# A change to a kernel

A Trainium2 kernel in Tile for eight cores. Each change is traced through the code before it is run; then its result is given, and at the end why.

## The inputs

From the reference program:

~~~python
D_MODEL = 1024
BATCH = 1
SEQ = 1024
DEPTH = 1
ATT_GROUPS = ((128, 1), (512, 4), (2048, 16))
ATT_HEADS_PER_GROUP = 4
ATT_HEADS = ATT_HEADS_PER_GROUP * len(ATT_GROUPS)
ATT_HEAD_DIM = 128
ATT_BLOCK = 128
ATT_W = ATT_HEADS * ATT_HEAD_DIM
ATT_OUT_W = ATT_HEADS_PER_GROUP * ATT_HEAD_DIM
RET_HEADS = 4
RET_QK_DIM = D_MODEL // RET_HEADS
RET_V_DIM = 2 * D_MODEL // RET_HEADS
RET_QK_W = RET_HEADS * RET_QK_DIM
RET_V_W = RET_HEADS * RET_V_DIM
RET_CHUNK = 128
D_FF = 4 * D_MODEL
IN_SPLITS = (ATT_W, ATT_W, ATT_W, RET_QK_W, RET_QK_W, RET_V_W, RET_V_W, D_MODEL, D_MODEL)
IN_W = sum(IN_SPLITS)
EPS = 1e-6
kernel_name = 'hybrid_dilated_attention_retention_block'
_drawn_inputs = setup_float32
def setup_float32(seed: int = 0) -> dict:
    key = jax.random.key(0)
    ks = jax.random.split(key, 14)
    def nrm(k, shape, scale):
        return scale * jax.random.normal(k, shape, jnp.float32)
    return {
        'x': nrm(ks[0], (BATCH, SEQ, D_MODEL), 1.0),
        'norm1_g': 1.0 + nrm(ks[1], (DEPTH, D_MODEL), 0.02),
        'w_in': nrm(ks[2], (DEPTH, D_MODEL, IN_W), D_MODEL ** -0.5),
        'q_norm_g': 1.0 + nrm(ks[3], (DEPTH, ATT_HEADS, ATT_HEAD_DIM), 0.02),
        'k_norm_g': 1.0 + nrm(ks[4], (DEPTH, ATT_HEADS, ATT_HEAD_DIM), 0.02),
        'ret_gn_g': 1.0 + nrm(ks[5], (DEPTH, RET_V_W), 0.02),
        'ret_gn_b': nrm(ks[6], (DEPTH, RET_V_W), 0.02),
        'w_proj_a': nrm(ks[7], (DEPTH, ATT_OUT_W, D_MODEL), ATT_OUT_W ** -0.5),
        'w_proj_b': nrm(ks[8], (DEPTH, RET_V_W, D_MODEL), RET_V_W ** -0.5),
        'w_out': nrm(ks[9], (DEPTH, D_MODEL, D_MODEL), D_MODEL ** -0.5),
        'norm2_g': 1.0 + nrm(ks[10], (DEPTH, D_MODEL), 0.02),
        'w_up': nrm(ks[11], (DEPTH, D_MODEL, D_FF), D_MODEL ** -0.5),
        'w_down': nrm(ks[12], (DEPTH, D_FF, D_MODEL), D_FF ** -0.5),
    }
def setup_float32(seed=0):
    import zlib
    import numpy as np
    out = dict(_drawn_inputs(seed))
    spreads = {}
    factors = {'norm1_g': 3.518,
     'q_norm_g': 8.0,
     'k_norm_g': 8.0,
     'ret_gn_g': 8.0,
     'ret_gn_b': 8.0,
     'norm2_g': 11.417}
    for name, (base, spread) in spreads.items():
        noise = np.random.default_rng([zlib.crc32(name.encode()), seed]).standard_normal(out[name].shape)
        drawn = base * np.exp(spread * noise) if base else spread * noise
        out[name] = jnp.asarray(drawn.astype(out[name].dtype))
    for name, factor in factors.items():
        out[name] = (out[name] * factor).astype(out[name].dtype)
    return out
def setup_inputs():
    return {k: jnp.asarray(v).astype(jnp.bfloat16) for k, v in setup_float32(0).items()}
~~~

## The kernel

This version passes the check below. Parts that the changes do not touch are left out, as marked.

~~~python
import numpy as np
import ml_dtypes
import concourse.bass as bass
from concourse import mybir
BF = mybir.dt.bfloat16
F32 = mybir.dt.float32
ALU = mybir.AluOpType
ACT = mybir.ActivationFunctionType
EPS = 1e-6
P = 128
NEG = -1.0e30
MANUAL = {mybir.EngineType.PE}
LNEXP = "natural_log_exp_and_others"
GROUPS = [list(range(8))]
def input_shard_spec():
    return {}
def _att_bias():
    i = np.arange(128)[:, None].astype(np.float64)
    j = np.arange(128)[None, :].astype(np.float64)
    out = np.zeros((4, 128, 3, 256), np.float32)
    for p in range(4):
        for g, dil in enumerate((1, 4, 16)):
# ... lines 23 to 33 left out
def _ret_table():
    b = np.arange(128)[:, None].astype(np.float64)
    c = np.arange(1024)[None, :].astype(np.float64)
    out = np.zeros((4, 128, 1024), np.float64)
    for p in range(4):
        lg = np.log(1.0 - 2.0 ** (-5.0 - p))
        d = c - b
        out[p] = np.where(d >= 0, np.exp(lg * np.maximum(d, 0.0)), 0.0) / 16.0
    return out.astype(ml_dtypes.bfloat16)
def _consts():
    eye = np.eye(128, dtype=np.float32)
    E = np.zeros((128, 4, 224), np.float32)
    for r in range(4):
        for i in range(r, 128, 4):
            E[i, r, 96 + (i - r) // 4] = 1.0
    H = np.zeros((128, 516), np.float32)
    for l in range(128):
        H[l, 4 * l + 3] = 1.0
    return np.concatenate([eye, E.reshape(128, 896), H], axis=1).astype(ml_dtypes.bfloat16)
def kernel(tc, ins, outs):
# ... lines 54 to 60 left out
    wup_d = ins["w_up"][0].rearrange("(k p) c -> p k c", p=P)
    wdn_d = ins["w_down"][0].rearrange("(k p) c -> p k c", p=P)
# ... lines 63 to 68 left out
    vec, act, pe, pool, sp = nc.vector, nc.scalar, nc.tensor, nc.gpsimd, nc.sync
    def bank(ps, tag, dtype=F32, name=None):
        n = 512 if dtype == F32 else 1024
        return ps.tile([P, n], dtype, tag=tag, name=name or tag)
    with tc.sbuf_pool(name="base", bufs=1, side="left") as base, \
            tc.sbuf_pool(name="wlate", bufs=1, side="left") as wl:
        ident = base.tile([P, 128], BF, name="ident")
        ones = base.tile([P, 128], BF, name="ones")
        sr = base.tile([P, 16, 512], BF, name="sr")
        send = sr[:, 0:8, :]
        recv = sr[:, 8:16, :]
        gat = sr[:].rearrange("p (r a) f -> p r (a f)", a=2)
        x_own = base.tile([P, 1024], BF, name="x_own")
        xT_own = base.tile([P, 8, 128], BF, name="xT_own")
        xg_own = base.tile([P, 8, 128], BF, name="xg_own")
        rB_own = base.tile([P, 128], F32, name="rB_own")
        prow = base.tile([8, 128], BF, name="prow")
        pcol = base.tile([P, 8], F32, name="pcol")
        gBT = base.tile([P, 8, 128], BF, name="gBT")
        g2T = base.tile([P, 8, 128], BF, name="g2T")
# ... lines 89 to 93 left out
        def load_x1():
            for t in range(4, 8):
                sp.dma_start(out=xt[t], in_=x[t * P:(t + 1) * P, :])
# ... lines 97 to 99 left out
        wout = wl.tile([P, 8, 1024], BF, name="wout")
        XT = wl.tile([P, 16, 512], BF, name="XT")
        W3 = wl.tile([P, 24, 512], BF, name="W3")
        wup0 = wl.tile([P, 8, 512], BF, name="wup0")
        wup = [wup0[:], W3[:, 0:8, :], W3[:, 8:16, :], W3[:, 16:24, :], XT[:, 0:8, :], XT[:, 8:16, :]]
        xT = XT[:].rearrange("p (k a) b -> p k (a b)", a=2)
        def w3(a, b, k):
            return W3[:, a:b, :].rearrange("p a b -> p (a b)").rearrange("p (k c) -> p k c", k=k)
        def load_up(i):
            sp.dma_start(out=wup[i], in_=wup_d[:, :, i * 512:(i + 1) * 512])
        right = tc.sbuf_pool(name="wproj", bufs=1, side="right")
        wp = right.__enter__()
        wpa = wp.tile([P, 4, 1024], BF, name="wpa")
        wpb = wp.tile([P, 16, 1024], BF, name="wpb")
        wgb = wp.tile([P, 8, 1024], BF, name="wgb")
        def prefetch():
            sp.dma_start(out=wgb[:], in_=w_in[:, :, 11776:12800])
            sp.dma_start(out=wpa[:], in_=wproja)
            sp.dma_start(out=wpb[:, 0:8, :], in_=wprojb[:, 0:8, :])
            sp.dma_start(out=wpb[:, 8:16, :], in_=wprojb[:, 8:16, :])
            sp.dma_start(out=wout[:], in_=wout_d)
            load_up(0)
        lnexp_after, pre_silu = [], []
        def nosync(later, earlier):
            tc.add_manual_dep(later.ins, earlier.ins.name,
                              mybir.DependencyInfo(mybir.DependencyClass.NoSync, mybir.DependencyReason.DATA), reason="table order")
        def rsqrt(dst, src, bias=0.0):
            a = act.activation(out=dst, in_=src, func=ACT.Ln, bias=bias)
            e = act.activation(out=dst, in_=dst, func=ACT.Exp, scale=-0.5)
            pre_silu.append(e)
            for p_ in lnexp_after:
                nosync(a, p_)
        def x_prep(ps, tag, ss, t, junk):
            tp = bank(ps, tag, BF)
            for k in range(8):
                pe.transpose(tp[:, k * 128:(k + 1) * 128], xt[t][:, k * 128:(k + 1) * 128], ident[:])
            vec.tensor_tensor(out=xT[:, :, t * 128:(t + 1) * 128],
                              in0=tp[:].rearrange("p (k t) -> p k t", k=8), in1=gBT[:], op=ALU.mult)
        def x_sq(ss, t, junk):
            act.activation(out=junk, in_=xt[t], func=ACT.Square, accum_out=ss[:, t:t + 1])
        def drive(units, *steps):
            for u in units:
                u()
                for g in steps:
                    next(g, None)
        def drain(g):
            for _ in g:
                pass
        def warm(ps, tag):
            tp = bank(ps, tag)
            for k in range(32):
                pe.matmul(tp[:, 0:128], lhsT=ones[:], rhs=ones[:], start=True, stop=True)
        def g_prep(ps, tag):
            tp = bank(ps, tag, BF)
            pe.transpose(tp[:, 0:8], prow[0:8, :], ident[0:8, 0:8])
            vec.tensor_copy(out=pcol[:, 0:8], in_=tp[:, 0:8])
            vec.tensor_copy(out=gBT[:], in_=pcol[:, 0:8].unsqueeze(2).to_broadcast([P, 8, 128]))
        def own_prep(ar, ps, tag):
            tp0 = bank(ps, tag, BF)
            pe.transpose(tp0[:, 0:8], prow2[0:8, :], ident[0:8, 0:8])
            g2c = ar.tile([P, 8], F32, name="g2c")
            vec.tensor_copy(out=g2c[:], in_=tp0[:, 0:8])
            pool.tensor_copy(out=g2T[:], in_=g2c[:].unsqueeze(2).to_broadcast([P, 8, 128]))
            tp = bank(ps, tag, BF)
            for k in range(8):
                pe.transpose(tp[:, k * 128:(k + 1) * 128], x_own[:, k * 128:(k + 1) * 128], ident[:])
            vec.tensor_copy(out=xT_own[:].rearrange("p k t -> p (k t)"), in_=tp[:])
            pool.tensor_tensor(out=xg_own[:], in0=xT_own[:], in1=gBT[:], op=ALU.mult)
            so = ar.tile([P, 1], F32, name="so")
            act.activation(out=x_own[:], in_=x_own[:], func=ACT.Square, accum_out=so[:])
            mo = ar.tile([P, 1], F32, name="mo")
            vec.tensor_scalar(out=mo[:], in0=so[:], scalar1=1.0 / 1024, scalar2=EPS, op0=ALU.mult, op1=ALU.add)
            ro = ar.tile([P, 1], F32, name="ro")
            rsqrt(ro[:], mo[:])
            rb = ar.tile([P, 128], BF, name="rbo", bufs=1)
            vec.tensor_scalar(out=rb[:], in0=ones[:], scalar1=ro[:], scalar2=None, op0=ALU.mult)
            yield
            rp = bank(ps, tag)
            pe.matmul(rp[:, 0:128], lhsT=rb[:], rhs=ident[:], start=True, stop=True)
            vec.tensor_copy(out=rB_own[:], in_=rp[:, 0:128])
        prow2 = base.tile([8, 128], BF, name="prow2")
        qrow = base.tile([6, 128], BF, name="qrow")
        def common_loads():
            pool.dma_start(out=prow2[:], in_=ins["norm2_g"][0].rearrange("(k p) -> k p", p=P))
            sp.dma_start(out=x_own[:], in_=x[bass.ds(spid * P, P), :])
        def retention():
            with tc.sbuf_pool(name="ret", bufs=1, side="left") as ar, \
                    tc.sbuf_pool(name="rwork", bufs=2, side="left") as wk_, \
                    tc.psum_pool(name="rps", bufs=1) as ps:
                ss = ar.tile([P, 8], F32, name="ss")
                wq, wk, wv, wg = w3(0, 4, 8), w3(4, 8, 8), W3[:, 8:16, :], W3[:, 16:24, :]
                rt = ar.tile([P, 1024], BF, name="rt")
                gnG = ar.tile([P, 512], BF, name="gnG")
                gnB = ar.tile([P, 512], BF, name="gnB")
                sp.dma_start(out=wq, in_=w_in[:, :, bass.ds(pair * 256 + 4608, 256)])
                sp.dma_start(out=wk, in_=w_in[:, :, bass.ds(pair * 256 + 5632, 256)])
                sp.dma_start(out=wv, in_=w_in[:, :, bass.ds(pair * 512 + 6656, 512)])
# ... lines 197 to 203 left out
                qT = ar.tile([P, 2, 1024], BF, name="qT")
                kT = ar.tile([P, 2, 1024], BF, name="kT")
                v = ar.tile([P, 8, 512], BF, name="v")
                sgt = ar.tile([P, 8, 512], BF, name="sgt")
                G2 = ar.tile([P, 8, 512], BF, name="G2")
                mse = ar.tile([P, 8], F32, name="mse")
                r2 = ar.tile([P, 8], F32, name="r2")
                r1 = ar.tile([P, 8], F32, name="r1")
                epsr = ar.tile([P, 8], F32, name="epsr")
                sT = [ar.tile([P, (8 - j) * 128], BF, name=f"sT{j}") for j in range(8)]
                class PS:
                    def tile(self, shape, dtype, tag=None, name=None):
                        return ps.tile(shape, dtype, tag=tag, name=name, bufs={"tp": 2, "mm": 3, "o": 3}[tag])
# ... lines 217 to 221 left out
                def stats(h):
                    s = slice(4 * h, 4 * h + 4)
                    vec.tensor_scalar(out=mse[:, s], in0=ss[:, s], scalar1=1.0 / 1024, scalar2=EPS, op0=ALU.mult, op1=ALU.add)
                    vec.reciprocal(out=r2[:, s], in_=mse[:, s])
                    rsqrt(r1[:, s], mse[:, s])
                    vec.tensor_scalar(out=epsr[:, s], in0=mse[:, s], scalar1=EPS, scalar2=None, op0=ALU.mult)
                def proj_T(dst, w, h, d):
                    pt = bank(psx, "mm")
                    for k in range(8):
                        pe.matmul(pt[:], lhsT=w[:, k, d * 128:(d + 1) * 128], rhs=xT[:, k, h * 512:(h + 1) * 512],
                                  start=(k == 0), stop=(k == 7))
                    act.copy(out=dst[:, d, h * 512:(h + 1) * 512], in_=pt[:])
                def proj_v(t):
                    pt = bank(psx, "mm")
                    for k in range(8):
                        pe.matmul(pt[:], lhsT=xT[:, k, t * 128:(t + 1) * 128], rhs=wv[:, k, :],
                                  start=(k == 0), stop=(k == 7))
                    act.activation(out=v[:, t, :], in_=pt[:], func=ACT.Copy, scale=r2[:, t:t + 1])
                silus = []
                def proj_g(t):
                    pt = bank(psx, "mm")
                    for k in range(8):
                        pe.matmul(pt[:], lhsT=xT[:, k, t * 128:(t + 1) * 128], rhs=wg[:, k, :],
                                  start=(k == 0), stop=(k == 7))
                    sl = act.activation(out=sgt[:, t, :], in_=pt[:], func=ACT.Silu, scale=r1[:, t:t + 1])
                    silus.append(sl)
                    for p_ in pre_silu:
                        nosync(sl, p_)
                    pool.tensor_tensor(out=G2[:, t, :], in0=sgt[:, t, :], in1=gnB[:], op=ALU.mult)
                    pool.tensor_tensor(out=sgt[:, t, :], in0=sgt[:, t, :], in1=gnG[:], op=ALU.mult)
                def qk(h, j):
                    q0 = max(j, 4 * h) * 128
                    n = (h + 1) * 512 - q0
                    pt = bank(psx, "mm")
                    for d in range(2):
                        pe.matmul(pt[:, 0:n], lhsT=kT[:, d, j * 128:(j + 1) * 128], rhs=qT[:, d, q0:q0 + n],
                                  start=(d == 0), stop=(d == 1))
                    o = q0 - j * 128
                    vec.tensor_tensor(out=sT[j][:, o:o + n], in0=pt[:, 0:n], in1=rt[:, o:o + n], op=ALU.mult)
                def av(i):
                    o = bank(psx, "o")
                    for j in range(i + 1):
                        pe.matmul(o[:], lhsT=sT[j][:, (i - j) * 128:(i - j + 1) * 128], rhs=v[:, j, :],
                                  start=(j == 0), stop=(j == i))
                    st = wk_.tile([P, 6], F32, tag="st", name="st")
                    mv = wk_.tile([P, 2], F32, tag="mv", name="mv")
                    rs = wk_.tile([P, 1], F32, tag="rs", name="rs")
                    nm = wk_.tile([P, 1], F32, tag="nm", name="nm")
                    vec.bn_stats(out=st[:], in_=o[:])
                    vec.bn_aggr(out=mv[:], in_=st[:])
                    rsqrt(rs[:], mv[:, 1:2], epsr[:, i:i + 1])
                    vec.tensor_scalar(out=nm[:], in0=mv[:, 0:1], scalar1=rs[:], scalar2=-1.0, op0=ALU.mult, op1=ALU.mult)
                    nr = wk_.tile([P, 512], BF, tag="nr", name="nr")
                    act.activation(out=nr[:], in_=o[:], func=ACT.Identity, bias=nm[:], scale=rs[:])
                    t1 = wk_.tile([P, 512], BF, tag="t1", name="t1")
                    vec.tensor_tensor(out=t1[:], in0=nr[:], in1=sgt[:, i, :], op=ALU.mult)
                    t2 = wk_.tile([P, 512], BF, tag="t2", name="t2")
                    vec.tensor_tensor(out=t2[:], in0=t1[:], in1=G2[:, i, :], op=ALU.add)
                    def fin():
                        tp = bank(psx, "tp", BF)
                        for c in range(4):
                            pe.transpose(tp[:, c * 128:(c + 1) * 128], t2[:, c * 128:(c + 1) * 128], ident[:])
                        act.copy(out=send[:, i, :], in_=tp[:, 0:512])
                    return fin
                def avs(chunks):
                    f = None
                    for i in chunks:
                        n = av(i)
                        yield
                        if f:
                            f()
                        f = n
                    yield
                    f()
                def junk():
                    return wk_.tile([P, 1024], BF, tag="junk", name="junk")[:]
                def xp(t, sq=True):
                    x_prep(psx, "tp", ss, t, None)
                    if sq:
                        x_sq(ss, t, junk())
                for t in range(4):
                    xp(t)
                drive([lambda d=d: proj_T(qT, wq, 0, d) for d in range(2)])
                stats(0)
                drive([lambda d=d: proj_T(kT, wk, 0, d) for d in range(2)])
                drive([lambda t=t: (proj_v(t), xp(t + 4)) for t in range(4)])
                own = own_prep(wk_, psx, "tp")
                drive([lambda d=d: proj_T(qT, wq, 1, d) for d in range(2)], own)
                stats(1)
                for t in range(8):
                    proj_g(t)
                    if t < 4:
                        qk(0, t)
                load_up(3)
                pre = act.preload_act_table_set(LNEXP)
                for si in silus:
                    nosync(pre, si)
                lnexp_after.append(pre)
                g = avs(range(4))
                drive([lambda d=d: proj_T(kT, wk, 1, d) for d in range(2)], g)
                load_up(1)
                def v_qk(t):
                    proj_v(t)
                    qk(1, 2 * t - 8)
                    qk(1, 2 * t - 7)
                drive([lambda t=t: v_qk(t) for t in range(4, 8)], g)
                drain(g)
                load_up(2)
                drain(avs(range(4, 8)))
                lnexp_after.clear()
                sched.__exit__(None, None, None)
        def attention():
            with tc.sbuf_pool(name="att", bufs=1, side="left") as ar, \
                    tc.sbuf_pool(name="awork", bufs=2, side="left") as wk_, \
                    tc.psum_pool(name="aps", bufs=1) as ps:
                ss = ar.tile([P, 8], F32, name="ss")
                wqk = [w3(2 * n, 2 * n + 2, 8) for n in range(6)]
                wv = w3(12, 18, 8).rearrange("p k (g c) -> p k g c", g=3)
                wga = w3(18, 22, 8)
                bias = ar.tile([P, 3, 256], F32, name="bias")
                cm = ar.tile([P, 1412], BF, name="cm")
                for m, nm in ((0, "q_norm_g"), (1, "k_norm_g")):
                    sp.dma_start(out=qrow[3 * m:3 * m + 3, :],
                                 in_=ins[nm][0].rearrange("(g h) d -> g h d", h=4)[:, bass.ds(pair, 1), :].rearrange("g h d -> (g h) d"))
                for g in range(3):
                    for m in range(2):
# ... lines 348 to 356 left out
                E = cm[:, 0:896].rearrange("p (r c) -> p r c", r=4)
                H = cm[:, 896:1412]
                qT = [ar.tile([P, 1024], BF, name=f"qT{g}") for g in range(3)]
                kT = [ar.tile([P, 1024], BF, name=f"kT{g}") for g in range(3)]
                va = ar.tile([P, 8, 128], BF, name="va")
                vb = ar.tile([P, 8, 256], BF, name="vb")
                mse = ar.tile([P, 8], F32, name="mse")
                r1 = ar.tile([P, 8], F32, name="r1")
                epsr = ar.tile([P, 8], F32, name="epsr")
                hilo = ar.tile([P, 8, 2], BF, name="hilo")
                rS = ar.tile([P, 8], F32, name="rS")
                eB = ar.tile([P, 1024], BF, name="eB")
                rB = ar.tile([P, 1024], F32, name="rB")
                gqk = ar.tile([P, 6], F32, name="gqk")
                class PS:
                    def tile(self, shape, dtype, tag=None, name=None):
                        return ps.tile(shape, dtype, tag=tag, name=name, bufs={"g": 3, "mm": 3, "o": 1, "den": 1}[tag])
                psx = PS()
                sched = tc.manual_schedule(engines=MANUAL)
                sched.__enter__()
                warm(psx, "g")
                g_prep(psx, "g")
                def stats(h):
                    s = slice(4 * h, 4 * h + 4)
                    vec.tensor_scalar(out=mse[:, s], in0=ss[:, s], scalar1=1.0 / 1024, scalar2=EPS, op0=ALU.mult, op1=ALU.add)
                    rsqrt(r1[:, s], mse[:, s])
                    vec.tensor_scalar(out=epsr[:, s], in0=mse[:, s], scalar1=EPS, scalar2=None, op0=ALU.mult)
                    vec.tensor_copy(out=hilo[:, s, 0], in_=r1[:, s])
                    vec.tensor_tensor(out=hilo[:, s, 1], in0=r1[:, s], in1=hilo[:, s, 0], op=ALU.subtract)
                    for src, dst in ((epsr, eB), (r1, rB)):
                        dg = wk_.tile([P, 4, 128], BF, tag="pB", name="dg")
                        vec.tensor_tensor(out=dg[:], in0=ident[:].unsqueeze(1).to_broadcast([P, 4, 128]),
                                          in1=src[:, s].unsqueeze(2).to_broadcast([P, 4, 128]), op=ALU.mult)
                        pb = bank(psx, "g")
                        pe.matmul(pb[:], lhsT=ones[:], rhs=dg[:].rearrange("p a b -> p (a b)"), start=True, stop=True)
                        act.copy(out=dst[:, h * 512:(h + 1) * 512], in_=pb[:])
                def stats_s(h):
                    s = slice(4 * h, 4 * h + 4)
                    pr = bank(psx, "g")
                    for r in range(4):
                        for j in range(4):
                            pe.matmul(pr[:, 2 * r:2 * r + 2], lhsT=E[:, r, 96 - 32 * j:224 - 32 * j], rhs=hilo[:, 4 * h + j, :],
                                      start=(j == 0), stop=(j == 3))
                    vec.tensor_reduce(out=rS[:, s], in_=pr[:, 0:8].rearrange("p (r t) -> p r t", t=2),
                                      axis=mybir.AxisListType.X, op=ALU.add)
                fins = []
                def proj_qk(h, g, m):
# ... lines 404 to 409 left out
                    sq = wk_.tile([P, 512], BF, tag="sq", name="sq")
                    act.activation(out=sq[:], in_=pt[:], func=ACT.Square)
                    def fin():
                        vec.tensor_tensor(out=sq[:], in0=sq[:], in1=eB[:, hs], op=ALU.add)
                        sp_ = bank(psx, "g")
                        pe.matmul(sp_[:], lhsT=ones[:], rhs=sq[:], start=True, stop=True)
                        rr = wk_.tile([P, 512], F32, tag="f", name="rr", bufs=3)
                        act.activation(out=rr[:], in_=sp_[:], func=ACT.Ln, scale=1.0 / 128)
                        act.activation(out=rr[:], in_=rr[:], func=ACT.Exp, scale=-0.5)
                        vec.scalar_tensor_tensor(out=dst[:, hs], in0=pt[:], scalar=gqk[:, 3 * m + g:3 * m + g + 1], in1=rr[:],
                                                 op0=ALU.mult, op1=ALU.mult)
                    fins.append(fin)
                    if len(fins) > 1:
                        fins.pop(0)()
                def tok_s(ap, h, r):
                    return ap[:, h * 512:(h + 1) * 512].rearrange("p (l r) -> p l r", r=4)[:, :, r]
                def proj_va(t):
                    pt = bank(psx, "mm")
                    for k in range(8):
                        pe.matmul(pt[:, 0:128], lhsT=xT[:, k, t * 128:(t + 1) * 128], rhs=wv[:, k, 0, :],
                                  start=(k == 0), stop=(k == 7))
                    act.activation(out=va[:, t, :], in_=pt[:, 0:128], func=ACT.Copy, scale=r1[:, t:t + 1])
                def proj_vb(t):
                    pt = bank(psx, "mm")
                    for k in range(8):
                        pe.matmul(pt[:, 0:256], lhsT=tok_s(xT[:, k, :], t // 4, t % 4), rhs=wv[:, k, 1:3, :].rearrange("p a b -> p (a b)"),
                                  start=(k == 0), stop=(k == 7))
                    act.activation(out=vb[:, t, :], in_=pt[:, 0:256], func=ACT.Copy, scale=rS[:, t:t + 1])
                def soft(h):
                    mA = wk_.tile([P, 4], BF, tag="mA", name="mA")
                    mB = wk_.tile([P, 4], BF, tag="mB", name="mB")
                    sA, sB = [], []
                    for u in range(4):
                        c = 4 * h + u
                        nA = 128 if c == 0 else 256
                        k0 = 0 if c == 0 else (c - 1) * 128
                        pt = bank(psx, "g")
                        pe.matmul(pt[:, 0:nA], lhsT=qT[0][:, c * 128:(c + 1) * 128], rhs=kT[0][:, k0:k0 + nA], start=True, stop=True)
                        s = wk_.tile([P, 256], F32, tag=f"sA{u}", name="sA", bufs=1)
                        vec.tensor_tensor_reduce(out=s[:, 0:nA], in0=pt[:, 0:nA], in1=bias[:, 0, 256 - nA:256], scale=1.0, scalar=NEG,
                                                 op0=ALU.add, op1=ALU.max, accum_out=mA[:, u:u + 1])
                        sA.append((s, nA))
                        nB = 128 * (h + 1)
                        pt = bank(psx, "g")
                        for g in (1, 2):
                            if h == 0:
                                keys = tok_s(kT[g], 0, u)
                            else:
                                keys = kT[g][:].rearrange("p (l r) -> p l r", r=4)[:, :, u]
                            pe.matmul(pt[:, (g - 1) * nB:g * nB], lhsT=tok_s(qT[g], h, u), rhs=keys, start=True, stop=True)
                        s = wk_.tile([P, 512], F32, tag=f"sB{u}", name="sB", bufs=1)
                        vec.tensor_tensor_reduce(out=s[:, 0:2 * nB].rearrange("p (g n) -> p g n", g=2),
                                                 in0=pt[:, 0:2 * nB].rearrange("p (g n) -> p g n", g=2),
                                                 in1=bias[:, 1:3, 256 - nB:256], scale=1.0, scalar=NEG,
                                                 op0=ALU.add, op1=ALU.max, accum_out=mB[:, u:u + 1])
                        sB.append((s, nB))
                        yield
                    yield
                    pm = bank(psx, "g")
                    for r in range(4):
                        for j in range(4):
                            pe.matmul(pm[:, r:r + 1], lhsT=E[:, r, 96 - 32 * j:224 - 32 * j], rhs=mA[:, j:j + 1],
                                      start=(j == 0), stop=(j == 3))
                    for j in range(4):
# ... lines 474 to 477 left out
                    nM = wk_.tile([P, 8], F32, tag="nM", name="nM")
                    vec.tensor_tensor(out=nM[:, 0:4], in0=pm[:, 0:4], in1=mB[:], op=ALU.max)
                    vec.tensor_tensor(out=nM[:, 4:8], in0=pm[:, 4:8], in1=mA[:], op=ALU.max)
                    nN = wk_.tile([P, 8], F32, tag="nN", name="nN")
                    vec.tensor_scalar(out=nN[:], in0=nM[:], scalar1=-1.0, scalar2=None, op0=ALU.mult)
                    yield
                    oT = bank(psx, "o")
                    dn = bank(psx, "den")
                    pts = []
                    for u in range(4):
                        s, nA = sA[u]
                        pA = wk_.tile([P, 256], BF, tag="pA", name="pA")
                        act.activation(out=pA[:, 0:nA], in_=s[:, 0:nA], func=ACT.Exp, bias=nN[:, 4 + u:5 + u])
                        s, nB = sB[u]
                        pB = wk_.tile([P, 512], BF, tag="pB", name="pB")
                        act.activation(out=pB[:, 0:2 * nB], in_=s[:, 0:2 * nB], func=ACT.Exp, bias=nN[:, u:u + 1])
                        tp = bank(psx, "g", BF)
                        n = 0
                        for b in range(nA // 128):
# ... lines 497 to 499 left out
                            pe.transpose(tp[:, n * 128:(n + 1) * 128], pB[:, b * 128:(b + 1) * 128], ident[:])
                            n += 1
                        pT = wk_.tile([P, 768], BF, tag=f"pT{u}", name="pT", bufs=1)
                        vec.tensor_copy(out=pT[:, 0:n * 128], in_=tp[:, 0:n * 128])
                        pts.append((pT, nA // 128, nB // 128))
                        yield
                    for u in range(4):
                        pT, a, _ = pts[u]
                        c = 4 * h + u
                        for b in range(a):
                            kb = c - (a - 1) + b
                            for dst, lhs in ((oT, va[:, kb, :]), (dn, ones[:])):
                                pe.matmul(dst[:, u * 128:(u + 1) * 128], lhsT=lhs, rhs=pT[:, b * 128:(b + 1) * 128],
                                          start=(u == 0 and b == 0), stop=False, skip_group_check=True)
                    yield
                    for u in range(4):
                        pT, a, nb = pts[u]
                        for g in range(2):
                            for b in range(nb):
                                n = a + g * nb + b
                                kt = 4 * b + u if h == 1 else u
                                last = g == 1 and b == nb - 1
                                for dst, lhs in ((oT, vb[:, kt, g * 128:(g + 1) * 128]), (dn, ones[:])):
                                    pe.matmul(dst[:].rearrange("p (l r) -> p l r", r=4)[:, :, u], lhsT=lhs,
                                              rhs=pT[:, n * 128:(n + 1) * 128], start=False, stop=last, skip_group_check=True)
                        yield
                    rc = wk_.tile([P, 512], F32, tag="f", name="rc", bufs=3)
                    act.activation(out=rc[:], in_=dn[:], func=ACT.Ln)
                    act.activation(out=rc[:], in_=rc[:], func=ACT.Exp, scale=-1.0)
                    vec.tensor_tensor(out=send[:, 4 * h:4 * h + 4, 0:128], in0=oT[:].rearrange("p (s t) -> p s t", s=4),
                                      in1=rc[:].rearrange("p (s t) -> p s t", s=4), op=ALU.mult)
                def gate_a(h, j):
                    hs = slice(h * 512, (h + 1) * 512)
                    if True:
                        pt = bank(psx, "mm")
                        for k in range(8):
                            pe.matmul(pt[:], lhsT=wga[:, k, j * 128:(j + 1) * 128], rhs=xT[:, k, hs], start=(k == 0), stop=(k == 7))
                        z = wk_.tile([P, 512], F32, tag="f", name="z", bufs=3)
                        vec.tensor_tensor(out=z[:], in0=pt[:], in1=rB[:, hs], op=ALU.mult)
                        vec.tensor_scalar(out=z[:], in0=z[:], scalar1=-80.0, scalar2=None, op0=ALU.max)
                        act.activation(out=z[:], in_=z[:], func=ACT.Exp, scale=-1.0)
                        act.activation(out=z[:], in_=z[:], func=ACT.Ln, bias=1.0)
                        act.activation(out=send[:, 4 * h:4 * h + 4, 128 + 128 * j:256 + 128 * j],
                                       in_=z[:].rearrange("p (s t) -> p s t", s=4), func=ACT.Exp, scale=-1.0)
                def gq_prep():
                    tp = bank(psx, "g", BF)
                    pe.transpose(tp[:, 0:6], qrow[0:6, :], ident[0:6, 0:6])
                    vec.tensor_scalar(out=gqk[:, 0:3], in0=tp[:, 0:3], scalar1=128.0 ** -0.5, scalar2=None, op0=ALU.mult)
                    vec.tensor_copy(out=gqk[:, 3:6], in_=tp[:, 3:6])
                def xp(t):
                    x_prep(psx, "g", ss, t, None)
                def xs(t):
                    x_sq(ss, t, wk_.tile([P, 1024], BF, tag="f", name="junk", bufs=3)[:])
# ... lines 553 to 564 left out
                proj_vb(0)
                fins.pop(0)()
                xs(4)
                drive([lambda t=t: (proj_vb(t), xs(t + 4)) for t in range(1, 4)], g0)
                drive([lambda t=t: proj_va(t) for t in range(2)], g0)
                stats(1)
                pool.memset(send[:, :, 384:512], 0.0)
                drive([lambda t=t: proj_va(t) for t in range(2, 4)], g0)
                drive([lambda n=n: proj_qk(1, n // 2, n % 2) for n in range(6)], g0)
                drain(g0)
                load_up(1)
                own = own_prep(wk_, psx, "g")
                gate_a(0, 0)
                fins.pop(0)()
                g1 = soft(1)
                drive([lambda n=n: gate_a(n // 2, n % 2) for n in range(1, 4)], g1)
                stats_s(1)
                drive([lambda t=t: proj_vb(t) for t in range(4, 8)] + [lambda t=t: proj_va(t) for t in range(4, 8)], g1, own)
                load_up(2)
                load_up(3)
                drain(g1)
                sched.__exit__(None, None, None)
        with tc.If(pid % 2 == 0) as cmp:
            retention()
        with cmp.Else():
            attention()
        with tc.sbuf_pool(name="post", bufs=1, side="left") as po, tc.psum_pool(name="tps", bufs=8) as tps:
            wup += [po.tile([P, 8, 512], BF, name=f"wup{i}")[:] for i in range(6, 8)]
            wd = [po.tile([P, 32, 512], BF, name="wd0")]
            with tc.manual_schedule(engines={mybir.EngineType.Pool}), \
                    tc.collective(replica_groups=GROUPS, shared_outs=[recv], sems=1) as cc:
                (rsem,) = cc.sems
                inc = cc.remote_dma_broadcast_einops(recv, send, remote_sem=rsem, rearrange="R p S f -> S p R f")
                cc.wait_inc(rsem, inc, acquire=[recv])
                for i in range(4, 8):
                    pool.dma_start(out=wup[i], in_=wup_d[:, :, i * 512:(i + 1) * 512])
                for i in range(2):
                    pool.dma_start(out=wd[0][:, 16 * i:16 * i + 16, :], in_=wdn_d[:, 16 * i:16 * i + 16, 0:512])
            def q4(ap):
                return ap.rearrange("p (c t) -> p c t", c=4)
            sgb = po.tile([P, 8, 128], BF, name="sgb")
            for hb in range(2):
                pt = bank(tps, "t")
                for c in range(4):
# ... lines 609 to 612 left out
                z = po.tile([P, 4, 128], F32, tag="z", name="z")
                vec.tensor_tensor(out=z[:], in0=q4(pt[:]), in1=rB_own[:].unsqueeze(1).to_broadcast([P, 4, 128]), op=ALU.mult)
                act.activation(out=sgb[:, 4 * hb:4 * hb + 4, :], in_=z[:], func=ACT.Sigmoid)
            yT = po.tile([P, 8, 128], BF, name="yT")
            for hb in range(2):
# ... lines 618 to 623 left out
                t1 = po.tile([P, 4, 128], F32, tag="y1", name="y1")
# ... lines 625 to 632 left out
                t2 = po.tile([P, 4, 128], F32, tag="y2", name="y2")
# ... lines 634 to 636 left out
            with tc.sbuf_pool(name="late", bufs=1, side="right") as la:
                wd.append(la.tile([P, 32, 512], BF, name="wd1"))
                for i in range(2):
                    sp.dma_start(out=wd[1][:, 16 * i:16 * i + 16, :], in_=wdn_d[:, 16 * i:16 * i + 16, 512:1024])
                hT = la.tile([P, 32, 128], BF, name="hT")
                x2T = la.tile([P, 8, 128], BF, name="x2T")
                xg2 = la.tile([P, 8, 128], BF, name="xg2")
# ... lines 644 to 655 left out
                o_sb = la.tile([P, 1024], BF, name="o_sb")
                x2 = la.tile([P, 1024], BF, name="x2")
                sq = la.tile([P, 8, 128], BF, name="sq2")
                rr = la.tile([P, 1], F32, name="rr2")
                mm = la.tile([P, 1], F32, name="mm2")
                act.activation(out=sq[:], in_=x2T[:], func=ACT.Square)
                for ub in range(8):
                    pt = bank(tps, "t")
                    for c in range(4):
                        f = 4 * ub + c
                        for k in range(8):
                            pe.matmul(pt[:, c * 128:(c + 1) * 128], lhsT=wup[f // 4][:, k, (f % 4) * 128:(f % 4 + 1) * 128], rhs=xg2[:, k, :],
                                      start=(k == 0), stop=(k == 7))
                    rl = la.tile([P, 512], F32, tag="rl", name="rl", bufs=2)
                    act.activation(out=rl[:], in_=pt[:], func=ACT.Relu)
                    vec.tensor_tensor(out=hT[:, 4 * ub:4 * ub + 4, :], in0=q4(pt[:]), in1=q4(rl[:]), op=ALU.mult)
                    if ub == 1:
                        p2 = bank(tps, "t")
                        for k in range(8):
                            pe.matmul(p2[:, 0:1], lhsT=sq[:, k, :], rhs=ones[:, 0:1], start=(k == 0), stop=(k == 7))
                        vec.tensor_scalar(out=mm[:], in0=p2[:, 0:1], scalar1=1.0 / 1024, scalar2=EPS, op0=ALU.mult, op1=ALU.add)
                        vec.reciprocal(out=rr[:], in_=mm[:])
                        p3 = bank(tps, "t", BF)
                        for k in range(8):
                            pe.transpose(p3[:, k * 128:(k + 1) * 128], x2T[:, k, :], ident[:])
                        act.copy(out=x2[:], in_=p3[:])
                with tc.collective(replica_groups=GROUPS, shared_outs=[gat], sems=5) as cc:
                    for n, (a, b) in enumerate(((0, 256), (256, 512), (512, 768), (768, 896), (896, 1024))):
                        pt = bank(tps, "t")
                        w = wd[a // 512]
                        for f in range(32):
                            pe.matmul(pt[:, 0:b - a], lhsT=hT[:, f, :], rhs=w[:, f, a % 512:a % 512 + b - a], start=(f == 0), stop=(f == 31))
                        vec.scalar_tensor_tensor(out=o_sb[:, a:b], in0=pt[:, 0:b - a], scalar=rr[:], in1=x2[:, a:b], op0=ALU.mult, op1=ALU.add)
                        inc = cc.remote_dma_broadcast_einops(gat[:, :, a:b], o_sb[:, a:b], remote_sem=cc.sems[n], repeat="R p f -> S p R f")
                        cc.wait_inc(cc.sems[n], inc, acquire=[gat[:, :, a:b]])
                        sp.dma_start(out=out[0].rearrange("(r p) f -> p r f", p=P)[:, :, a:b], in_=gat[:, :, a:b])
~~~

## The check

Each version is built for the chip and then run in the instruction-level simulator with its race detector on. The run must end, and the outputs must be finite and agree with the reference within bounds. A version can fail by a data race, a semaphore race, a deadlock, NaN or inf, wrong values, a read of memory that it has not written, or a refusal by the build. The simulator fills memory that was never written with NaN and refuses most reads of bytes that still belong to an earlier tile. Tile gives a tile its slot at its first write; tiles of one tag take their slots in the order in which the code first writes them, while other ready work may be reordered; a deadlock over slots is found when the kernel is built.

## Change 1, to the kernel above

~~~diff
--- before.py
+++ after.py
@@ -123,6 +123,9 @@
         def nosync(later, earlier):
             tc.add_manual_dep(later.ins, earlier.ins.name,
                               mybir.DependencyInfo(mybir.DependencyClass.NoSync, mybir.DependencyReason.DATA), reason="table order")
+        def after(later, earlier):
+            tc.add_manual_dep(later.ins, earlier.ins.name,
+                              mybir.DependencyInfo(mybir.DependencyClass.Sync, mybir.DependencyReason.DATA), reason="queue order")
         def rsqrt(dst, src, bias=0.0):
             a = act.activation(out=dst, in_=src, func=ACT.Ln, bias=bias)
             e = act.activation(out=dst, in_=dst, func=ACT.Exp, scale=-0.5)
@@ -173,6 +176,8 @@
             rsqrt(ro[:], mo[:])
             rb = ar.tile([P, 128], BF, name="rbo", bufs=1)
             vec.tensor_scalar(out=rb[:], in0=ones[:], scalar1=ro[:], scalar2=None, op0=ALU.mult)
+            yield
+            yield
             yield
             rp = bank(ps, tag)
             pe.matmul(rp[:, 0:128], lhsT=rb[:], rhs=ident[:], start=True, stop=True)
@@ -284,15 +289,15 @@
                         act.copy(out=send[:, i, :], in_=tp[:, 0:512])
                     return fin
                 def avs(chunks):
-                    f = None
+                    f = []
                     for i in chunks:
-                        n = av(i)
+                        f.append(av(i))
                         yield
-                        if f:
-                            f()
-                        f = n
-                    yield
-                    f()
+                        if len(f) > (1 if i < 5 else 2):
+                            f.pop(0)()
+                    for n in f:
+                        yield
+                        n()
                 def junk():
                     return wk_.tile([P, 1024], BF, tag="junk", name="junk")[:]
                 def xp(t, sq=True):
@@ -312,12 +317,11 @@
                     proj_g(t)
                     if t < 4:
                         qk(0, t)
-                load_up(3)
                 pre = act.preload_act_table_set(LNEXP)
                 for si in silus:
                     nosync(pre, si)
                 lnexp_after.append(pre)
-                g = avs(range(4))
+                g = avs(range(8))
                 drive([lambda d=d: proj_T(kT, wk, 1, d) for d in range(2)], g)
                 load_up(1)
                 def v_qk(t):
@@ -325,9 +329,8 @@
                     qk(1, 2 * t - 8)
                     qk(1, 2 * t - 7)
                 drive([lambda t=t: v_qk(t) for t in range(4, 8)], g)
+                load_up(2)
                 drain(g)
-                load_up(2)
-                drain(avs(range(4, 8)))
                 lnexp_after.clear()
                 sched.__exit__(None, None, None)
         def attention():
@@ -374,7 +377,6 @@
                 psx = PS()
                 sched = tc.manual_schedule(engines=MANUAL)
                 sched.__enter__()
-                warm(psx, "g")
                 g_prep(psx, "g")
                 def stats(h):
                     s = slice(4 * h, 4 * h + 4)
@@ -428,13 +430,13 @@
                     for k in range(8):
                         pe.matmul(pt[:, 0:128], lhsT=xT[:, k, t * 128:(t + 1) * 128], rhs=wv[:, k, 0, :],
                                   start=(k == 0), stop=(k == 7))
-                    act.activation(out=va[:, t, :], in_=pt[:, 0:128], func=ACT.Copy, scale=r1[:, t:t + 1])
+                    vec.tensor_scalar(out=va[:, t, :], in0=pt[:, 0:128], scalar1=r1[:, t:t + 1], scalar2=None, op0=ALU.mult)
                 def proj_vb(t):
                     pt = bank(psx, "mm")
                     for k in range(8):
                         pe.matmul(pt[:, 0:256], lhsT=tok_s(xT[:, k, :], t // 4, t % 4), rhs=wv[:, k, 1:3, :].rearrange("p a b -> p (a b)"),
                                   start=(k == 0), stop=(k == 7))
-                    act.activation(out=vb[:, t, :], in_=pt[:, 0:256], func=ACT.Copy, scale=rS[:, t:t + 1])
+                    vec.tensor_scalar(out=vb[:, t, :], in0=pt[:, 0:256], scalar1=rS[:, t:t + 1], scalar2=None, op0=ALU.mult)
                 def soft(h):
                     mA = wk_.tile([P, 4], BF, tag="mA", name="mA")
                     mB = wk_.tile([P, 4], BF, tag="mB", name="mB")
@@ -464,7 +466,6 @@
                                                  op0=ALU.add, op1=ALU.max, accum_out=mB[:, u:u + 1])
                         sB.append((s, nB))
                         yield
-                    yield
                     pm = bank(psx, "g")
                     for r in range(4):
                         for j in range(4):
@@ -503,29 +504,31 @@
                         vec.tensor_copy(out=pT[:, 0:n * 128], in_=tp[:, 0:n * 128])
                         pts.append((pT, nA // 128, nB // 128))
                         yield
-                    for u in range(4):
-                        pT, a, _ = pts[u]
-                        c = 4 * h + u
-                        for b in range(a):
-                            kb = c - (a - 1) + b
-                            for dst, lhs in ((oT, va[:, kb, :]), (dn, ones[:])):
-                                pe.matmul(dst[:, u * 128:(u + 1) * 128], lhsT=lhs, rhs=pT[:, b * 128:(b + 1) * 128],
+                    def acc(dst, lhsA, lhsB):
+                        for u in range(4):
+                            pT, a, _ = pts[u]
+                            c = 4 * h + u
+                            for b in range(a):
+                                pe.matmul(dst[:, u * 128:(u + 1) * 128], lhsT=lhsA(c - (a - 1) + b), rhs=pT[:, b * 128:(b + 1) * 128],
                                           start=(u == 0 and b == 0), stop=False, skip_group_check=True)
-                    yield
-                    for u in range(4):
-                        pT, a, nb = pts[u]
-                        for g in range(2):
-                            for b in range(nb):
-                                n = a + g * nb + b
-                                kt = 4 * b + u if h == 1 else u
-                                last = g == 1 and b == nb - 1
-                                for dst, lhs in ((oT, vb[:, kt, g * 128:(g + 1) * 128]), (dn, ones[:])):
-                                    pe.matmul(dst[:].rearrange("p (l r) -> p l r", r=4)[:, :, u], lhsT=lhs,
-                                              rhs=pT[:, n * 128:(n + 1) * 128], start=False, stop=last, skip_group_check=True)
-                        yield
+                            if u % 2 == 1:
+                                yield
+                        for u in range(4):
+                            pT, a, nb = pts[u]
+                            for g in range(2):
+                                for b in range(nb):
+                                    n = a + g * nb + b
+                                    pe.matmul(dst[:].rearrange("p (l r) -> p l r", r=4)[:, :, u],
+                                              lhsT=lhsB(4 * b + u, g),
+                                              rhs=pT[:, n * 128:(n + 1) * 128], start=False, stop=(g == 1 and b == nb - 1),
+                                              skip_group_check=True)
+                            if u % 2 == 1:
+                                yield
+                    yield from acc(dn, lambda kb: ones[:], lambda kt, g: ones[:])
                     rc = wk_.tile([P, 512], F32, tag="f", name="rc", bufs=3)
                     act.activation(out=rc[:], in_=dn[:], func=ACT.Ln)
                     act.activation(out=rc[:], in_=rc[:], func=ACT.Exp, scale=-1.0)
+                    yield from acc(oT, lambda kb: va[:, kb, :], lambda kt, g: vb[:, kt, g * 128:(g + 1) * 128])
                     vec.tensor_tensor(out=send[:, 4 * h:4 * h + 4, 0:128], in0=oT[:].rearrange("p (s t) -> p s t", s=4),
                                       in1=rc[:].rearrange("p (s t) -> p s t", s=4), op=ALU.mult)
                 def gate_a(h, j):
@@ -577,11 +580,16 @@
                 gate_a(0, 0)
                 fins.pop(0)()
                 g1 = soft(1)
-                drive([lambda n=n: gate_a(n // 2, n % 2) for n in range(1, 4)], g1)
+                gate_a(0, 1)
+                next(g1)
+                gate_a(1, 0)
+                next(g1)
+                next(g1)
+                gate_a(1, 1)
                 stats_s(1)
+                next(g1)
                 drive([lambda t=t: proj_vb(t) for t in range(4, 8)] + [lambda t=t: proj_va(t) for t in range(4, 8)], g1, own)
                 load_up(2)
-                load_up(3)
                 drain(g1)
                 sched.__exit__(None, None, None)
         with tc.If(pid % 2 == 0) as cmp:
@@ -596,10 +604,11 @@
                 (rsem,) = cc.sems
                 inc = cc.remote_dma_broadcast_einops(recv, send, remote_sem=rsem, rearrange="R p S f -> S p R f")
                 cc.wait_inc(rsem, inc, acquire=[recv])
-                for i in range(4, 8):
-                    pool.dma_start(out=wup[i], in_=wup_d[:, :, i * 512:(i + 1) * 512])
-                for i in range(2):
-                    pool.dma_start(out=wd[0][:, 16 * i:16 * i + 16, :], in_=wdn_d[:, 16 * i:16 * i + 16, 0:512])
+                late = [pool.dma_start(out=wup[i], in_=wup_d[:, :, i * 512:(i + 1) * 512]) for i in range(3, 7)]
+            w7 = sp.dma_start(out=wup[7], in_=wup_d[:, :, 7 * 512:8 * 512])
+            after(w7, late[0])
+            for i in range(2):
+                after(sp.dma_start(out=wd[0][:, 16 * i:16 * i + 16, :], in_=wdn_d[:, 16 * i:16 * i + 16, 0:512]), late[0])
             def q4(ap):
                 return ap.rearrange("p (c t) -> p c t", c=4)
             sgb = po.tile([P, 8, 128], BF, name="sgb")
@@ -679,8 +688,8 @@
                         for k in range(8):
                             pe.transpose(p3[:, k * 128:(k + 1) * 128], x2T[:, k, :], ident[:])
                         act.copy(out=x2[:], in_=p3[:])
-                with tc.collective(replica_groups=GROUPS, shared_outs=[gat], sems=5) as cc:
-                    for n, (a, b) in enumerate(((0, 256), (256, 512), (512, 768), (768, 896), (896, 1024))):
+                with tc.collective(replica_groups=GROUPS, shared_outs=[gat], sems=4) as cc:
+                    for n, (a, b) in enumerate(((0, 256), (256, 512), (512, 768), (768, 1024))):
                         pt = bank(tps, "t")
                         w = wd[a // 512]
                         for f in range(32):
~~~

### Trace

1. Hunks in order.
 - `after`: a new helper adding a Sync dependency.
 - `own_prep`: two more `yield` lines before `rp`, the PE broadcast and the write of `rB_own`.
 - `avs`: a list of pending `fin`s (tags `t2`, `tp`, `o`), one generator over `range(8)`. `load_up(3)` leaves retention and `load_up(2)` moves before `drain(g)`.
 - Attention: `warm` goes, and the `va`/`vb` evacuations move from `act` to `vec`.
 - `soft`: one yield goes, and `acc` runs `dn` first and then `oT`, with `rc` between them.
 - The driving of `g1` is unrolled, and `load_up(3)` goes.
 - Exchange: `wup[3..6]` load on Pool; `wup[7]` and both halves of `wd0` load on SP after `late[0]`.
 - Tail: four slices and `sems=4`.

2. `after` calls `.ins` on two DMA results, as `nosync` does on activations, with class Sync. The edges run from `late[0]` on Pool to SP DMAs written after it. Nothing before `late[0]` depends on `w7` or `wd0`, so no cycle forms.

3. `own_prep` in retention: who advances it, and how often? Its body is printed without a gap. Before the change it had one yield, so the second `next` ran `rp` and `vec.tensor_copy(out=rB_own[:], in_=rp[:, 0:128])`. Now three yields stand there, so the write needs a fourth `next`. The driver is `drive([lambda d=d: proj_T(qT, wq, 1, d) for d in range(2)], own)`. It has two units and gives two calls.
 - Call 1: `prow2` transpose, `xT_own`, `so`, `ro`, `rb`; stops at yield 1.
 - Call 2: resumes and stops at yield 2.
 Neither call reaches `rp`.

4. Is `own` advanced again in retention? The later lines are all printed: `stats(1)`, the `proj_g`/`qk` loop, `pre`, the drives with `g`, `drain(g)`, `lnexp_after.clear()`, the schedule exit. Every drive and drain there names `g`. The left-out parts of retention stand before `own` is created. The hunk offsets (284 to 289, then 312 to 317) show the lines between, with the `own` drive, unchanged. So `rB_own` is not written in the retention branch.

5. Does another line write `rB_own` on those cores? Attention calls `own_prep` too, and its drive has four `proj_vb` and four `proj_va` units: eight calls, so the write is traced there at call 4. That branch is the `Else` of `tc.If(pid % 2 == 0)`. Trace-time bookkeeping sees a writer, which gives the tile a slot. A core taking the retention branch does not execute it. The tile belongs to `base`, open for the whole kernel, so no other pool's tile is laid over it.

6. Is it read on those cores? After the branches, on every core, `vec.tensor_tensor(out=z[:], in0=q4(pt[:]), in1=rB_own[:]...` reads all 128 columns, then `Sigmoid` writes `sgb`. A retention core therefore reads 512 bytes per partition that it never wrote; the simulator filled them with NaN. `z` and `sgb` become NaN, and `sgb` is the gate for what follows. This is certain on every schedule.

7. `avs` order. The six calls in the drives give `av(0)`, `av(1)`, then after v_qk(4), (5), (6), (7): `av(2)`, `av(3)`, `av(4)`, `av(5)`. `av(4)` reads `sT[4]` and `v[:, 4, :]`; `qk(1, 4)` ran in v_qk(6) and `proj_v(4)` in v_qk(4). `av(5)` needs `qk(1, 5)`, also v_qk(6). `av(6)` and `av(7)` run in the drain. Every producer precedes its reader.

8. `t2` has two slots; can the longer list lock? After i=4 the list is [4]; i=5 leaves [4, 5]. `av(6)` wants the slot of `t2(4)`, freed by the transposes of `fin(4)`. On PE the matmuls of `av(6)` come first and do not need `t2(6)`, then `fin(4)` follows. Likewise `t2(7)` waits on `fin(5)`, after the matmuls of `av(7)`. Bank `o(7)` needs `o(4)`, whose readers do not wait on a later `fin`. No cycle.

9. `va`/`vb`: `tensor_scalar` reads one PSUM tensor with an fp32 `[P, 1]` scalar and writes bf16 to SBUF. The Trainium skill's PSUM page allows VectorE PSUM reads, and the narrow-write rule concerns PSUM destinations only.

10. `soft`: `lhsB(4 * b + u, g)` at h=0 has nb=1, so b=0 and kt=u; at h=1 it is the old 4b+u. `dn` and `oT` each get one start at u=0, b=0, in their own bank, and the skill clears flags over one bank only, so the groups stay apart. `va` and `vb` are first read in the `oT` pass. For g1 there are four calls by hand and eight in the drive, twelve in all: four score steps, one after `nN`, four transposes, three of `dn`. The `oT` pass falls in `drain(g1)`, after all projections. Part of `soft` is left out; that does not touch step 6.

11. Exchange and tail: `wup[3]` lies in `W3[:, 16:24]`, which both branches read earlier; tracked tile accesses order the Pool load after them. Slots 3 to 7 are each loaded once, slots 0 to 2 earlier. In the tail, a=768, b=1024 gives 256 columns of `wd[1]`, 256:512, and a 1 KiB output per bank; four semaphores serve n=0..3.

12. Weighing: steps 7 to 11 yield no fault. Steps 3 to 6 give one that is certain. The first event is the read of unwritten `rB_own` on the retention cores; the NaN in `z` is its consequence and could be what gets reported. The forecast is a failure by a read of never-written memory, with NaN as the neighbouring reading.

Verdict before the run: it reads memory that it has not written, or goes out of bounds (chance of passing: 3 in 100).

### Result

The version read memory that it had not written, or went out of bounds.

~~~text
concourse.bass_interp.WorkerFailure: Worker process crashed during simulation: 1 (exit code 1), 3 (exit code 1), 5 (exit code 1), 7 (exit code 1)
Worker 1 raised RuntimeError: Attempt to read data for sbuf tensor rB_own_115 (id: 12) accessed memory that's uninitialized
(The other workers' errors are in this exception's `raised`, and on stderr.)
~~~

## Trying a fix

Steps 3 to 6 found this: `rB_own_115` is the `rB_own` that retention's two calls of `own` leave unwritten. Workers 1, 3, 5 and 7 are likely the retention cores; the lines that set `pid` are left out. One `drain(own)` after the `proj_g` loop supplies the write.

~~~diff
--- before.py
+++ after.py
@@ -318,4 +318,5 @@
                     if t < 4:
                         qk(0, t)
+                drain(own)
                 pre = act.preload_act_table_set(LNEXP)
                 for si in silus:
~~~

The drain carries `own` past its last two yields, so the matmul into `rp` and the copy into `rB_own` run in the retention arm, as call 4 does in attention. Both extra yields stay. The tail takes one `tp` slot, needs no ScalarE table and precedes `avs`, so no slot cycle appears. What remains is a fault that the crash hid, in the reordered `avs`, `soft` or the exchange loads, or a cause in left-out lines. Chance of passing: 85 in 100.

The patched version passed the check.

The run confirms that finishing `own` in retention closes the refused read; it was not run on a chip. The patch cures the fault and keeps the three `yield` lines, but one `drain` takes the last two steps together after the `proj_g` loop, so they space nothing there. Passing `own` beside `g` to the `v_qk` drive, whose four units suffice, is another place. The lines that set `pid` stay left out, but the patch adds code to the retention arm alone and the refused read is gone, which bears out that the named workers ran retention.

## Why change 1 failed

The deciding rule comes from the code: a generator runs only as far as its `next` calls take it, and each branch drives its own `own_prep`. Before the change one `yield` stood ahead of the write and retention gave two calls, so the second performed it.

On a chip (not run) leftover SBUF bytes would scale the `Sigmoid` argument for `sgb`, so the gate would be wrong: real harm.

The trace in hindsight. The forecast was right. Step 3 decided it, and steps 4 to 6 carried it to the read after the join.

One clause of step 6 did not come about: `z` and `sgb` did not become NaN, because the simulator refused the read of `rB_own` itself. That settles step 12's open point.

Recounted: six calls of `g` in the retention drives; four plus eight calls for `g1`.

Step 4 places the left-out lines of retention before `own` is created, and the results agree. Since the patched version adds only `drain(own)` and passes, steps 7 to 11 were right to find no fault that the check would report.

To carry over. When a change adds `yield` lines to a generator used in several branches, count in each branch the `next` calls it receives against the `yield` lines ahead of its last write, and see who reads that write after the join.
